# A change to a kernel

A Trainium2 kernel in raw Bass. Each change is traced through the code before it is run; then its result is given, and at the end why.

## The inputs

From the reference program:

~~~python
D_MODEL = 1024
BATCH = 1
SEQ = 512
DEPTH = 2
DEC_BATCH = 1
DEC_SEQ = 64
PAST_LEN = 128
CHUNK = 64
N_A = DEPTH // 2
N_B = DEPTH - N_A
RET_HEADS = 4
RET_DK = D_MODEL // RET_HEADS
RET_DV = 2 * RET_DK
RET_V = RET_HEADS * RET_DV
FOX_HEADS = 16
FOX_DH = D_MODEL // FOX_HEADS
FOX_W = FOX_HEADS * FOX_DH
D_FF = 2816
Q_BLOCK = 128
ROPE_BASE = 10000.0
EPS = 1e-6
kernel_name = "yoco_retention_fox_macaron_stream"
_drawn_inputs = setup_inputs
def setup_inputs(seed: int = 0) -> dict:
    key = jax.random.key(seed)
    ks = jax.random.split(key, 24)
    nrm = lambda k, shape, scale: jax.random.normal(k, shape, jnp.float32) * scale
    gain = lambda k, shape: 1.0 + 0.05 * jax.random.normal(k, shape, jnp.float32)
    return {
        'x_prompt': nrm(ks[0], (BATCH, SEQ, D_MODEL), 1.0),
        'x_sample': nrm(ks[1], (DEC_BATCH, DEC_SEQ, D_MODEL), 1.0),
        'state_ret': nrm(ks[2], (N_A, DEC_BATCH, RET_HEADS, RET_DK, RET_DV), 0.1),
        'cache_k': nrm(ks[3], (DEC_BATCH, PAST_LEN, FOX_HEADS, FOX_DH), 1.0),
        'cache_v': nrm(ks[4], (DEC_BATCH, PAST_LEN, FOX_HEADS, FOX_DH), 1.0),
        'cache_logf': jax.nn.log_sigmoid(3.0 + nrm(ks[5], (DEC_BATCH, PAST_LEN, FOX_HEADS), 1.0)),
        'ffn1_g': gain(ks[6], (DEPTH, D_MODEL)),
        'ffn1_w_in': nrm(ks[7], (DEPTH, D_MODEL, 2 * D_FF), D_MODEL ** -0.5),
        'ffn1_w_out': nrm(ks[8], (DEPTH, D_FF, D_MODEL), D_FF ** -0.5),
        'mix_g': gain(ks[9], (DEPTH, D_MODEL)),
        'ffn2_g': gain(ks[10], (DEPTH, D_MODEL)),
        'ffn2_w_in': nrm(ks[11], (DEPTH, D_MODEL, 2 * D_FF), D_MODEL ** -0.5),
        'ffn2_w_out': nrm(ks[12], (DEPTH, D_FF, D_MODEL), D_FF ** -0.5),
        'ret_w_in': nrm(ks[13], (N_A, D_MODEL, 2 * D_MODEL + 2 * RET_V), D_MODEL ** -0.5),
        'ret_gn_g': gain(ks[14], (N_A, RET_V)),
        'ret_w_out': nrm(ks[15], (N_A, RET_V, D_MODEL), RET_V ** -0.5),
        'kv_g': gain(ks[16], (D_MODEL,)),
        'fox_w_kvf': nrm(ks[17], (D_MODEL, 2 * FOX_W + FOX_HEADS), D_MODEL ** -0.5),
        'fox_b_f': jnp.linspace(1.0, 5.0, FOX_HEADS, dtype=jnp.float32) + nrm(ks[18], (FOX_HEADS,), 0.1),
        'fox_w_q': nrm(ks[19], (N_B, D_MODEL, FOX_W), D_MODEL ** -0.5),
        'fox_w_out': nrm(ks[20], (N_B, FOX_W, D_MODEL), FOX_W ** -0.5),
        'final_g': gain(ks[21], (D_MODEL,)),
    }
def setup_inputs(seed=0):
    import zlib
    import numpy as np
    out = dict(_drawn_inputs(seed))
    spreads = {}
    factors = {'state_ret': 6.378, 'cache_logf': 4.347}
    for name, (base, spread) in spreads.items():
        noise = np.random.default_rng([zlib.crc32(name.encode()), seed]).standard_normal(out[name].shape)
        drawn = base * np.exp(spread * noise) if base else spread * noise
        out[name] = __import__('jax').numpy.asarray(drawn.astype(out[name].dtype))
    for name, factor in factors.items():
        out[name] = (out[name] * factor).astype(out[name].dtype)
    return out
~~~

## The kernel

This version passes the check below. Parts that the changes do not touch are left out, as marked.

~~~python
from contextlib import ExitStack
import numpy as np
import concourse.bass as bass
from concourse import mybir
F32 = mybir.dt.float32
F32R = mybir.dt.float32r
BF16 = mybir.dt.bfloat16
I32 = mybir.dt.int32
ALU = mybir.AluOpType
ACT = mybir.ActivationFunctionType
AX_X = mybir.AxisListType.X
P = 128
D = 1024
KD = D // P
TP, TS = 512, 64
T = TP + TS
TA = T // 2
# ... lines 18 to 28 left out
EPS = 1e-6
RAW, SPLIT = 4, 2
# ... lines 31 to 40 stand in the diff
SUMS = [S1, DIF, S2, S4]
TT = 5
ROWS = [P, P, P, P, TS]
# ... lines 44 to 48 left out
S_PLACE = ({3: (2, 0), 2: (3, 0), 0: (3, 384), 1: (6, 0)}, {3: (4, 0), 2: (5, 0), 0: (5, 384), 1: (7, 0)})
# ... lines 50 to 54 left out
PT_PLACE = (((2, 0), (3, 0), (6, 0)), ((4, 0), (5, 0), (6, 256)))
# ... lines 56 to 58 left out
S_BANK_RET = [5, 7, 4, 6, 5]
# ... lines 60 to 69 left out
C_COS, C_SIN, C_ID, C_TRI, C_TRIS = 0, T, 2 * T, 2 * T + P, 2 * T + 2 * P
C_QDEC = C_TRIS + TS
C_KDEC = C_QDEC + HEADS * TS
# ... lines 73 to 99 left out
def encoder(nc, A, O):
    sections, group0 = [], {}
    def ffn_sections(name):
        for part, (j0, n) in enumerate(FF_PARTS):
# ... lines 104 to 112 left out
    first, units_of, blocks, following, at = {}, {}, {}, {}, 0
# ... lines 114 to 128 left out
    def done(g):
        return g - g // KF
    fhi_at = {}
    def comes(g, products):
        for i in products:
            fhi_at[g, i] = len(fhi_at) + 1
# ... lines 135 to 141 stand in the diff
            for a in more:
                comes(a, (G11, DIF))
            comes(g, (U22,))
            for a in more:
                comes(a, (S2,))
            comes(g, (S4,))
# ... lines 148 to 162 left out
    with ExitStack() as ctx:
# ... lines 164 to 185 left out
        nv, ny, nt = [sb("fixed", n, [P, TT]) for n in ("nv", "ny", "nt")]
        place["sums"] = place["fixed"]
        dg = sb("fixed", "dg", [P, T])
# ... lines 189 to 201 left out
        ident = const[:, C_ID:C_ID + P]
        for region in ("ffn", "ret", "kv", "fox", "io"):
            place[region] = place["fixed"]
        acth = sb("ffn", "acth", [P, KD, T], F32R)
        actl = sb("ffn", "actl", [P, KD, T], F32R)
        place["tail"] = place["ffn"]
        u2, u4 = [sb("ffn", n, [P, 2, TA]) for n in ("u2", "u4")]
        place["entry"] = place["ffn"]
        gate = sb("ffn", "gate", [P, 2, T])
# ... lines 211 to 213 left out
        up = sb("ffn", "up", [P, 2, T])
        mix = sb("ffn", "mix", [P, 2, 3, TA])
        xmh = sb("ffn", "xmh", [P, QUADS, 3, TA], F32R)
        xml = sb("ffn", "xml", [P, QUADS, 3, TA], F32R)
# ... lines 218 to 289 left out
        ps = ctx.enter_context(nc.psum_tensor("ps", [P, 8, 512], F32))
# ... lines 291 to 303 left out
        made = [sem(f"made_{n}") for n in names]
        seeded1 = sem("seeded1")
        seeded2 = sem("seeded2")
# ... lines 307 to 309 left out
        u2_ready = sem("u2_ready")
# ... lines 311 to 313 left out
        up_ready = sem("up_ready")
# ... lines 315 to 326 left out
        x_in = [sem(f"x_in{i}") for i in range(4)]
        masks_ready = sem("masks_ready")
        setup = sem("setup")
        gt_ready = sem("gt_ready")
        gains_ready = sem("gains_ready")
        xt_ready = sem("xt_ready")
        h0_act = sem("h0_act")
        h0_dve = sem("h0_dve")
# ... lines 335 to 342 left out
        newton = sem("newton")
        diag_ready = sem("diag_ready")
        spread = sem("spread")
        rstd_ready = sem("rstd_ready")
# ... lines 347 to 453 left out
        def sums_at(g, i):
            return 4 * (done(g) - 1) + SUMS.index(i) + 1
# ... lines 456 to 458 left out
            return spare(5 + t // 2)[:, DK * (t % 2):DK * (t % 2) + DK]
# ... lines 460 to 466 stand in the diff
        def squares_in(norm, j):
            return ssq if j == 0 else (sq, dg)[j % 2]
        def squared_at(norm, j):
            return KD * norm + j + 1
        def added_at(norm, j):
            return (KD - 1) * norm + j
        @block.sync
        def _(sp):
            def load(u, s, src, kt):
                g = closing.get(u - u % 4, None) if isinstance(u, int) else None
                if g is not None:
                    sp.wait_ge(factor_ready[U22 if u % 2 else G12], done(g - 2 + u % 4 // 2))
# ... lines 479 to 481 left out
            def load_pair(g, row, src):
                s = (2 * g + row) % RAW
                units = next((opening[a] for a in (g, g - 1) if a in opening), None)
                if units is None and (g - 2) % KF:
                    sp.wait_ge(factor_ready[U22 if row else G12], done(g - 2))
# ... lines 487 to 493 left out
            def ffn(w_in, w_out, name):
                w_in, w_out = tiles_of(w_in), tiles_of(w_out)
                for part, (j0, n) in enumerate(FF_PARTS):
                    g0, u1 = group0[name, part], first[f"{name}_out{part}"]
                    for i in range(n):
                        for row in range(2):
                            if g0 + i >= 2:
                                load_pair(g0 + i, row, w_in[j0 + i + KF * row])
                    for j in range(KD):
                        load(u1 + j, j, w_out[j][:, j0:j0 + n, :], n)
# ... lines 504 to 507 left out
            def x_quarter(n):
                c = slice(256 * n, 256 * n + 256)
                sp.dma_start(xtok[:, 0:4, c], A["x_prompt"][0].rearrange("(i p) d -> p i d", p=P)[:, :, c]).then_inc(x_in[n], 16)
                sp.dma_start(xtok[0:TS, 4, c], A["x_sample"][0][:, c]).then_inc(x_in[n], 16)
# ... lines 512 to 610 left out
        def factor_hi(act, g, i):
            first_of_all, units = g % KF == 1, opening.get(g - (g % KF == 1))
            if g > 1:
                act.wait_ge(made[i], done(g - 1))
            if units and (i < G12 or not first_of_all):
                act.wait_ge(unit_done, units - (KD - 1 if i < G12 else 1 if i < U22 else 0))
            if first_of_all and i >= G12:
                act.wait_ge(pair_done, 2 * (g // KF) + (1 if i < U22 else 2))
            if i in SUMS:
                act.wait_ge(sums_ready, sums_at(g, i))
            else:
                act.wait_ge(pair_in[(2 * g + (i == U22)) % RAW], 16 * (g // 2 + 1))
            nc.scalar.copy(entry(wh, i), source(g, i)).then_inc(fhi_ready, 1)
        def factor_lo(dve, g, i):
            dve.wait_ge(fhi_ready, fhi_at[g, i])
            nc.vector.tensor_tensor(entry(wl, i), source(g, i), entry(wh, i).bitcast(F32), ALU.subtract) \
                .then_inc(factor_ready[i], 1)
        def weight_sums(dve, g, which):
            a11, a12, a21, a22 = [quarter(g, row, col) for row in range(2) for col in range(2)]
            s1, s3, s2, s4 = [ws[:, n, :, :] for n in range(4)]
            for i in which:
                if i == S1:
                    dve.wait_ge(pair_in[(2 * g) % RAW], 16 * (g // 2 + 1))
                    dve.wait_ge(pair_in[(2 * g + 1) % RAW], 16 * (g // 2 + 1))
                if g > 1:
                    dve.wait_ge(factor_ready[i], done(g - 1))
                if i in (S2, S4):
                    dve.wait_ge(sums_ready, sums_at(g, i) - (2 if i == S2 else 1))
                out, in0, in1, op = {S1: (s1, a21, a22, ALU.add), DIF: (s3, a11, a21, ALU.subtract),
                                     S2: (s2, s1, a11, ALU.subtract), S4: (s4, a12, s2, ALU.subtract)}[i]
                nc.vector.tensor_tensor(out, in0, in1, op).then_inc(sums_ready, 1)
        def pair_hi(act, n, row):
            g, units = KF * n, opening[KF * n]
            if units:
                act.wait_ge(unit_done, units - 1 + row)
            act.wait_ge(pair_in[(2 * g + row) % RAW], 16 * (g // 2 + 1))
            nc.scalar.copy(slot(wh, row, KD), raw[:, (2 * g + row) % RAW, :, :]).then_inc(pair_hi_ready, 1)
        def pair_lo(dve, n, row):
            g = KF * n
            dve.wait_ge(pair_hi_ready, 2 * n + row + 1)
            nc.vector.tensor_tensor(slot(wl, row, KD), raw[:, (2 * g + row) % RAW, :, :], slot(wh, row, KD).bitcast(F32),
                                    ALU.subtract).then_inc(pair_lo_ready, 1)
# ... lines 653 to 687 left out
        def _(act):
# ... lines 689 to 693 left out
            def square(norm, j):
                if j == 0 and norm:
                    act.wait_ge(msum_ready, norm)
                if j >= 3:
                    act.wait_ge(sq_added, added_at(norm, j - 2))
                nc.scalar.activation(squares_in(norm, j)[:, :], h[:, j, :], ACT.Square).then_inc(squared, 1)
# ... lines 700 to 703 left out
            def x_plain(n, j):
                if n == 3 and j >= APART:
                    act.wait_ge(unit_done, first["fox_out"] + KD)
                nc.scalar.activation(xh[:, j, :], h[:, j, :], ACT.Copy, scale=gain_of(n, j)).then_inc(xfhi_ready, 1)
            def x_apart(n, q):
                act.wait_ge(pair_done, 2 * n + 2)
                act.wait_ge(mixed, mixed_at(n, "apart", q))
                nc.scalar.activation(xh[:, q, TA:T], apart_x[:, q % 2, :], ACT.Copy, scale=gain_of(n, q)).then_inc(xfhi_ready, 1)
            def x_scaled(n, q):
                if q >= 2:
                    act.wait_ge(mixed, mixed_at(n, "sums", q - 2))
                nc.scalar.activation(scaled_x[:, q % 2, :], h[:, q, TA:T], ACT.Copy, scale=gain_of(n, q)) \
                    .then_inc(scaled_ready, 1)
# ... lines 717 to 739 stand in the diff
                    def activated(g):
                        act.wait_ge(prod_ready, g + 1)
                        nc.scalar.copy(acth[:, g - g0, :], up[:, g % 2, :]).then_inc(act_hi, 1)
# ... lines 743 to 745 left out
                    def bank(g, i):
                        return ps[:, 4 * (g % 2) + BANK[i], 0:TA]
                    def summed(g):
                        act.wait_ge(made[S1], done(g))
                        if done(g) > 2:
                            act.wait_ge(late_ready, done(g) - 2)
                        nc.scalar.copy(u4[:, g % 2, :], bank(g, S1)).then_inc(u4_ready, 1)
                    a0 = g0 + (part == 0)
                    for g in range(a0, g0 + n):
# ... lines 755 to 758 left out
                        if g > a0 or part:
                            act.wait_ge(made[G11], done(g))
                            if g >= 2:
                                act.wait_ge(gate_ready, g - 1)
                            nc.scalar.copy(bank(g, S2), bank(g, G11)).then_inc(seeded1, 1)
                        if g > a0:
                            factor_hi(act, g, G12)
                        if more:
                            factor_hi(act, g + 1, G11)
                            factor_hi(act, g + 1, DIF)
                        if g == g0 + 2 and part == 0 and entry is not None:
                            entry()
# ... lines 771 to 783 stand in the diff
                        if g > g0:
                            gated(g - 1)
# ... lines 786 to 799 left out
            def token_major(j):
# ... lines 801 to 803 left out
                nc.scalar.copy(ytok[0:TS, 4, P * j:P * j + P], ps[0:TS, 5 + 2 * (j % 2), 0:P]).then_inc(ytok_ready, 1)
# ... lines 805 to 808 left out
                act.dma_start(grow[g0:g0 + 8, :], A[name].rearrange("(k p) -> k p", p=P)).then_inc(grow_in, 16)
            act.dma_start(bf[:, :], A["fox_b_f"].rearrange("(h a) -> h a", a=1)).then_inc(const_in, 16)
# ... lines 811 to 823 stand in the diff
                    if t:
# ... lines 825 to 850 stand in the diff
                    if u is not None:
                        split_hi(act, u + 2, (u + 2) // 4, (u + 2) % 4, ret_blocks(u + 2))
                def values(t):
                    act.wait_ge(vt_done, TT * hd + t + 1)
                    nc.scalar.copy(vtok[0:ROWS[t], t, :], ps[0:ROWS[t], 4 + t % 2, :]).then_inc(vhi_ready, 1)
                    act.wait_ge(kt_done, TT * hd + t + 1)
                    at = C_KDEC + TT * hd + t
                    nc.scalar.activation(ktok[0:ROWS[t], t, :], ps[0:ROWS[t], 6 + t % 2, 0:DK], ACT.Copy,
                                         scale=const[0:ROWS[t], at:at + 1]).then_inc(khi_ready, 1)
                def decayed_hi(t):
                    act.wait_ge(masked, TT * hd + t + 1)
                    r, a, z = (P, STOFF[t], STOFF[t] + TP - P * t) if t < 4 else (TS, 1280, 1280 + TS)
                    nc.scalar.copy(sTh[0:r, a:z], sT[0:r, a:z]).then_inc(shi_ready, 1)
# ... lines 864 to 866 left out
                def rows(t):
                    act.wait_ge(o_done, TT * hd + t + 1)
                    nc.scalar.copy(otok[0:ROWS[t], t, :], ps[0:ROWS[t], O_BANK[t], :]).then_inc(otok_ready, 1)
# ... lines 870 to 894 left out
                for c in range(2):
                    act.wait_ge(sp_done, 2 * hd + c + 1)
                    nc.scalar.copy(sp_out[:, c, :], ps[:, SP_BANK[c], :]).then_inc(sp_copied, 1)
# ... lines 898 to 901 left out
                for f in range(4):
# ... lines 903 to 905 left out
                    nc.scalar.copy((ogh if hd < HEADS - 1 else ogh2)[:, f, :], ogt[:, f, :]).then_inc(ogh_ready, 1)
            for hd in range(HEADS):
                head(hd)
            for n in range(KD):
# ... lines 910 to 912 left out
                if n == KD - 1:
                    pair_hi(act, 1, 0)
                act.wait_ge(taken, RET_O[HEADS - 1] + n + 1)
                x_plain(1, n)
                square(1, n)
# ... lines 918 to 924 stand in the diff
                def take(i, s):
                    n = n0 + 4 * i + s
                    if n == 3:
                        act.wait_ge(fwp_ready, 2)
                        nc.scalar.copy(fwh[:, :, :], fwp[:, :, :]).then_inc(fwh_ready, 1)
                    if n == KD:
                        act.wait_ge(gate_step, GATE_ABS)
                        nc.scalar.activation(le[:, :], la[:, :], ACT.Exp, scale=-1.0).then_inc(exp_ready, 1)
# ... lines 933 to 949 left out
                    nc.scalar.copy(kvtok[0:TS, s % 2, 4, :], ps[0:TS, 5 + 2 * (s % 2), 0:P]).then_inc(kvtok_ready, 1)
# ... lines 951 to 966 left out
            def exp_head(t, e):
                for n, i in enumerate(S_TILES[e]):
                    if e and n == 2 and t:
                        prompt_hi(t - 1)
                    act.wait_ge(max_ready, 9 * t + MAX_ORDER.index((e, i)) + 1)
# ... lines 972 to 978 left out
            def copy_first(t, e):
                act.wait_ge(pt_done, 7 * t + 3 * e + 1)
                nc.scalar.copy(pt[:, e, 0:512], ps[:, PT_PLACE[e][0][0], :]).then_inc(first_copied, 1)
            def copy_third(t, e):
                bank, c0 = PT_PLACE[e][2]
                act.wait_ge(pt_done, 7 * t + 3 * e + 3)
                nc.scalar.copy(pt[:, e, 1024:1280], ps[:, bank, c0:c0 + 256]).then_inc(third_copied, 1)
            def copy_sample(t):
                act.wait_ge(pt_done, 7 * t + 7)
                nc.scalar.copy(pts[:, 0, :], ps[:, 7, 256:256 + P]).then_inc(pts_copied, 1)
                nc.scalar.copy(pts[0:TS, 1, :], ps[0:TS, 7, 256 + P:512]).then_inc(pts_copied, 1)
            def prompt_hi(t):
                act.wait_ge(av_done, 2 * t + 1)
                nc.scalar.copy(fox_hi(t)[:, 0:TP], ps[:, 7, :]).then_inc(foxh_ready, 1)
            def sample_hi(t):
# ... lines 994 to 996 left out
                nc.scalar.copy(fox_hi(t)[:, TP:T], sample_out(t)).then_inc(foxh_ready, 1)
# ... lines 998 to 1015 left out
            def take_fox(i, s):
# ... lines 1017 to 1023 left out
                if QUADS <= n < KD - 1:
                    x_sums(3, n - QUADS)
                    if n < APART:
                        x_scaled(3, n - QUADS + 2)
                if n == KD - 1:
                    for j in range(APART, KD):
                        x_plain(3, j)
            def first_row(eng, g, which):
                if which == 2:
# ... lines 1033 to 1039 stand in the diff
            act.wait_ge(tail_step, TAIL_STEPS)
            act.wait_ge(ytok_ready, 2 * KD)
            for t in TAIL_ACT:
                o = ytok[0:ROWS[t], t, :]
                nc.scalar.activation(o, o, ACT.Copy, scale=ty[0:ROWS[t], t:t + 1]).then_inc(y_act, 1)
        @block.vector
        def _(dve):
# ... lines 1047 to 1052 left out
            def gain_of(n, j):
                at = (G_FFN1, G_FFN2)[n % 2] + KD * (n // 2) + j
                return gains[:, at:at + 1]
            def x_plain(n, j):
                dve.wait_ge(xfhi_ready, x_at[n, "plain", j])
                nc.vector.scalar_tensor_tensor(xl[:, j, :], h[:, j, :], gain_of(n, j), xh[:, j, :].bitcast(F32),
                                               ALU.mult, ALU.subtract).then_inc(xfactor_ready, 1)
            def x_apart(n, q):
                if q >= 2:
                    dve.wait_ge(xfactor_ready, x_at[n, "apart", q - 2])
                nc.vector.tensor_tensor(apart_x[:, q % 2, :], h[:, q, TA:T], h[:, q, 0:TA], ALU.subtract).then_inc(mixed, 1)
            def x_apart_lo(n, q):
                dve.wait_ge(xfhi_ready, x_at[n, "apart", q])
                nc.vector.scalar_tensor_tensor(xl[:, q, TA:T], apart_x[:, q % 2, :], gain_of(n, q),
                                               xh[:, q, TA:T].bitcast(F32), ALU.mult, ALU.subtract).then_inc(xfactor_ready, 1)
            def x_mix(n, q):
                e, o, m = h[:, q, :], h[:, QUADS + q, :], mix[:, q % 2, :, :]
                dve.wait_ge(scaled_ready, QUADS * n + q + 1)
                if q >= 2:
                    dve.wait_ge(xfactor_ready, x_at[n, "sums", q - 2])
                nc.vector.scalar_tensor_tensor(m[:, 0, :], o[:, TA:T], gain_of(n, QUADS + q), scaled_x[:, q % 2, :],
                                               ALU.mult, ALU.subtract).then_inc(mixed, 1)
                dve.wait_ge(mixed, mixed_at(n, "sums", q) - 2)
                nc.vector.scalar_tensor_tensor(m[:, 1, :], e[:, 0:TA], gain_of(n, q), m[:, 0, :],
                                               ALU.mult, ALU.add).then_inc(mixed, 1)
                dve.wait_ge(mixed, mixed_at(n, "sums", q) - 1)
                nc.vector.scalar_tensor_tensor(m[:, 2, :], o[:, 0:TA], gain_of(n, QUADS + q), m[:, 1, :],
                                               ALU.mult, ALU.subtract).then_inc(mixed, 1)
            def x_sums(n, q):
# ... lines 1082 to 1088 stand in the diff
                    dve.wait_ge(ssx_ready, TT)
                else:
                    dve.wait_ge(msum_ready, n_norm[0] - 1)
                def step(instruction):
                    n_newton[0] += 1
                    instruction.then_inc(newton, 1)
                    dve.wait_ge(newton, n_newton[0])
                if early:
                    step(nc.vector.tensor_scalar(nv[:, :], ssx[:, :], 1.0 / D, EPS, ALU.mult, ALU.add))
                else:
                    nc.vector.tensor_scalar(nv[0:TS, 4:5], ps[0:TS, bank, 4:5], 1.0 / D, EPS, ALU.mult, ALU.add).then_inc(newton, 1)
                    n_newton[0] += 1
                    step(nc.vector.tensor_scalar(nv[:, 0:4], ps[:, bank, 0:4], 1.0 / D, EPS, ALU.mult, ALU.add))
                step(nc.vector.tensor_scalar(ny[:, :].bitcast(I32), nv[:, :].bitcast(I32), -0.5, RSQRT_SEED,
                                             ALU.mult, ALU.add))
                for _ in range(3):
# ... lines 1105 to 1111 stand in the diff
                dve.wait_ge(spread, n_norm[0])
                nc.vector.tensor_copy(rstd[:, :], pair_psum(bank)).then_inc(rstd_ready, 1)
                dve.wait_ge(rstd_ready, n_norm[0])
            def take_rstd_apart():
                dve.wait_ge(spread, n_norm[0])
                nc.vector.tensor_copy(rstd[:, TP:T], ps[:, 2, 0:TS])
                nc.vector.tensor_copy(rstd[:, 0:TP], ps[:, 7, :]).then_inc(rstd_ready, 1)
                dve.wait_ge(rstd_ready, n_norm[0])
# ... lines 1120 to 1140 left out
            def add_square(norm, j):
                dve.wait_ge(squared, squared_at(norm, j))
                if j > 1:
                    dve.wait_ge(sq_added, added_at(norm, j - 1))
                add = nc.vector.tensor_tensor(ssq[:, :], ssq[:, :], squares_in(norm, j)[:, :], ALU.add)
                add.then_inc(sq_added, 1)
            def take_last(u, j, s):
# ... lines 1148 to 1152 left out
                    dve.wait_ge(yt_done, j - 1)
                nc.vector.tensor_scalar(yT[:, j % 2, :], h[:, j, :], gains[:, G_FIN + j:G_FIN + j + 1], None, ALU.mult) \
# ... lines 1155 to 1183 stand in the diff
                    x_apart_lo(n, q)
                    if q + 2 < QUADS:
                        x_apart(n, q + 2)
                dve.wait_ge(pair_done, 2 * n + 1)
                nc.vector.tensor_tensor(gate[:, 0, :], pair_psum(0), rstd[:, :], ALU.mult).then_inc(gate_ready, 1)
            def ffn(name, gain, entry=None):
                for part, (j0, n) in enumerate(FF_PARTS):
                    g0, u1 = group0[name, part], first[f"{name}_out{part}"]
                    def bank(g, i):
                        return ps[:, 4 * (g % 2) + BANK[i], 0:TA]
                    def late(g):
                        dve.wait_ge(made[DIF], done(g))
                        dve.wait_ge(u4_ready, done(g))
# ... lines 1197 to 1200 left out
                    def early(g):
                        dve.wait_ge(made[U22], done(g))
                        dve.wait_ge(u2_ready, done(g))
                        nc.vector.tensor_tensor(up[:, g % 2, 0:TA], bank(g, U22), u2[:, g % 2, :], ALU.add) \
                            .then_inc(up_ready, 1)
                    def gates(g):
                        dve.wait_ge(made[G12], done(g))
                        dve.wait_ge(made[S4], done(g))
# ... lines 1209 to 1213 left out
                    def gated(g):
                        dve.wait_ge(silu_ready, g + 1)
                        dve.wait_ge(up_ready, g + 1)
# ... lines 1217 to 1222 left out
                    a0 = g0 + (part == 0)
# ... lines 1224 to 1260 left out
                    def take_out(i, s):
# ... lines 1262 to 1266 left out
                        if part == LAST:
                            norm = {"ffn1_0": 0, "ffn2_0": 2, "ffn1_1": 3}[name]
                            if j:
                                x_tile(j - 1, gain)
                            if j > 1:
                                add_square(norm, j - 1)
                            if j == KD - 1:
                                x_tile(j, gain)
                                add_square(norm, j)
                    section(dve, f"{name}_out{part}", split_lo, take_out, lead=lead_lo)
# ... lines 1277 to 1298 stand in the diff
            nc.vector.tensor_copy(trib[:, :], const[:, C_TRI:C_TRI + P]).then_inc(masks_ready, 1)
            nc.vector.tensor_copy(trisb[:, :], const[:, C_TRIS:C_TRIS + TS]).then_inc(masks_ready, 1)
            def head(hd):
# ... lines 1302 to 1339 left out
                def keys(t):
# ... lines 1341 to 1345 left out
                    at = C_KDEC + TT * hd + t
# ... lines 1347 to 1361 left out
                def gated(f):
                    at = G_GN + 4 * hd + f
# ... lines 1364 to 1402 left out
                for t in range(TT):
                    nc.vector.bn_aggr(mv[0:ROWS[t], t, :], bst[0:ROWS[t], t, :]).then_inc(gn_step, 1)
# ... lines 1405 to 1443 left out
            nc.vector.memset(mv[:, :, :], 1.0).then_inc(setup, 1)
            for hd in range(HEADS):
                head(hd)
            for n in range(KD):
# ... lines 1448 to 1453 left out
                if n:
                    x_plain(1, n - 1)
                if n > 1:
                    add_square(1, n - 1)
            x_plain(1, KD - 1)
            pair_lo(dve, 1, 1)
# ... lines 1460 to 1466 stand in the diff
            n_gate = [1]
# ... lines 1468 to 1555 left out
            def max_heads(t):
                dve.wait_ge(keys_in[t % 2], 16 * KEY_LOADS * (t // 2 + 1))
                for e, i in MAX_ORDER:
                    dve.wait_ge(qk_done, 7 * t + S_SCORED[e][i])
                    bank, c0 = S_PLACE[e][i]
# ... lines 1561 to 1614 left out
            def take_fox(i, s):
# ... lines 1616 to 1626 left out
                if n == KD - 1:
                    for j in range(APART, KD):
                        x_plain(3, j)
            def first_row(eng, g, which):
                if which == 2:
                    pair_lo(eng, 3, 0)
            section(dve, "fox_out", split_lo, take_fox, lead=first_row)
# ... lines 1634 to 1640 stand in the diff
                n_tail[0] += 1
                instruction.then_inc(tail_step, 1)
# ... lines 1643 to 1654 left out
            for t in TAIL_DVE:
                o = ytok[0:ROWS[t], t, :]
                nc.vector.tensor_scalar(o, o, ty[0:ROWS[t], t:t + 1], None, ALU.mult).then_inc(y_dve, 1)
        @block.gpsimd
        def _(pool):
# ... lines 1660 to 1690 left out
            def decayed_queries(hd):
# ... lines 1692 to 1694 left out
                for c in range(2):
                    at = C_QDEC + TS * hd
                    nc.gpsimd.tensor_tensor(qd[:, c, :], qk[:, c, TP:T], const[:, at:at + TS], ALU.mult).then_inc(qd_ready, 1)
# ... lines 1698 to 1744 left out
        def _(pe):
# ... lines 1746 to 1772 left out
            def sum_partitions(bank=4):
                n_norm[0] += 1
                pe.wait_ge(sq_added, (KD - 1) * (n_norm[0] - 1))
                for t in range(TT):
                    mm = nc.tensor.matmul(ps[0:ROWS[t], bank, t:t + 1], ssq[:, P * t:P * t + ROWS[t]], ones[:, 0:1],
                                          start=True, stop=True)
                mm.then_inc(msum_ready, 1)
            def spread_rstd(k, bank=4):
                if k == SPREAD_AT:
                    pe.wait_ge(diag_ready, TT * n_norm[0])
# ... lines 1783 to 1785 left out
            def spread_apart(g):
                pe.wait_ge(up_ready, g + 1)
                pe.wait_ge(diag_ready, TT * n_norm[0])
                nc.tensor.matmul(ps[:, 2, 0:TS], ones[:, :], dg[:, TP:T], start=True, stop=True)
                nc.tensor.matmul(ps[:, 7, :], ones[:, :], dg[:, 0:TP], start=True, stop=True).then_inc(spread, 1)
            def factor_block(b, i, q):
# ... lines 1792 to 1799 left out
                if q == QUADS - 1:
                    mm.then_inc(made[i], 1)
            def block_product(n, g, b, i, arrives=False):
                pe.wait_ge(factor_ready[i], g - n)
                if not (isinstance(g, int) and g < 2):
                    if i == G11:
                        pe.wait_ge(gate_ready, g - 1)
                    if i == DIF:
                        pe.wait_ge(up_ready, g - 1)
                if i == S2 or i == G12 and arrives:
                    pe.wait_ge(seeded1, g - n)
                if i == S1:
                    pe.wait_ge(seeded2, g - n)
# ... lines 1813 to 1837 left out
            def factors(name, part, norm=False, turn=None, midway=None):
                n, g0, groups = FFNS.index(name), group0[name, part], FF_PARTS[part][1]
                units = opening[g0]
                if part == 0:
                    plain_pair(n, units, norm, turn, midway)
                    if name == "ffn1_1":
# ... lines 1844 to 1852 stand in the diff
                    for i in (G11, DIF, S2, G12, S1):
                        block_product(n, g0, 0, i)
# ... lines 1855 to 1861 left out
            def settled(name, part, u):
                g = group0[name, part] + FF_PARTS[part][1]
                if u < 4:
                    pe.wait_ge(gate_ready, g - 1 + u // 2)
                    pe.wait_ge(up_ready, g - 1 + u // 2)
# ... lines 1867 to 1896 left out
            def ffn(name, norm=True, arrives=None, midway=None):
                for part, (j0, n) in enumerate(FF_PARTS):
                    factors(name, part, norm and part == 0, arrives if part == 0 else None, midway if part == 0 else None)
                    n0 = n_act[0]
                    n_act[0] += n
                    if name == "ffn2_1" and part == LAST:
                        last_out(f"{name}_out{part}", n0, n)
                    else:
                        units(f"{name}_out{part}", acth, actl, lambda k: pe.wait_ge(act_ready, n0 + k + 1),
                              lambda j: settled(name, part, j))
            pe.wait_ge(ident_in, 16)
            pe.wait_ge(grow0_in, 16)
            nc.tensor.transpose(ps[:, 0, 0:G_MIX], grow[0:G_MIX, :], ident[0:G_MIX, 0:G_MIX]).then_inc(gt_ready, 1)
# ... lines 1910 to 1926 stand in the diff
                    turn_x(QUADS + k)
            pe.wait_ge(setup, 3)
            ffn("ffn1_0", arrives=turn_ahead)
            def head(hd):
# ... lines 1931 to 1956 left out
                def scores(t):
                    bank = S_BANK_RET[t]
                    if t == 4:
                        pe.wait_ge(masked, TT * hd + 1)
                    else:
                        pe.wait_ge(vtok_ready if bank < 6 else ktok_ready, TT * hd + (5 if bank % 2 == 0 else 4))
# ... lines 1963 to 1975 left out
                def turned(f):
                    if f >= 2:
                        pe.wait_ge(ogt_ready, 8 * hd + 2 * (f - 1))
                    for t in range(TT):
                        r = ROWS[t]
                        out = ps[:, 6 + f % 2, P * t:P * t + P] if t < 4 else ps[:, 4 + f % 2, 0:TS]
                        mm = nc.tensor.transpose(out, otok[0:r, t, P * f:P * f + P], ident[0:r, 0:r])
                    mm.then_inc(ot_done, 1)
# ... lines 1984 to 2040 left out
                turned(2)
                turned(3)
                if hd == HEADS - 1:
                    for n in range(KD):
                        output(n, hd)
            for hd in range(HEADS):
                head(hd)
            ffn("ffn2_0", midway=lambda: sum_partitions(6))
            def by_token(n, s):
                pe.wait_ge(taken, first["k"] + n + 1)
                if not (isinstance(n, int) and n < 2):
                    pe.wait_ge(kvtok_ready, 2 * (n - 1))
                for t in range(TT):
                    r = ROWS[t]
                    out = ps[:, 4 + 2 * (s % 2), P * t:P * t + P] if t < 4 else ps[0:TS, 5 + 2 * (s % 2), 0:P]
                    mm = nc.tensor.transpose(out, kvt[:, s % 2, P * t:P * t + r], ident)
# ... lines 2057 to 2121 left out
            def scores(t):
# ... lines 2123 to 2129 left out
                for order, masks in zip(S_ORDER, MASK_ORDER):
                    for e, i in order:
                        r = slice(TS * e, TS * e + TS)
                        bank, c0 = S_PLACE[e][i]
                        nc.tensor.matmul(ps[:, bank, c0:c0 + KEYS[i]], qT[r, t % 4, P * i:P * i + P], kTp[r, b, 0:KEYS[i]],
                                         start=True, stop=False)
                    for e, i in masks:
                        bank, c0 = S_PLACE[e][i]
# ... lines 2138 to 2151 left out
            def turn_weights(t, e):
                pe.wait_ge(p_ready, 3 * t + e + 1)
                for n, blocks_n in enumerate(PT_BLOCKS):
                    bank, c0 = PT_PLACE[e][n]
# ... lines 2156 to 2226 left out
            pe.wait_ge(fox_ready, 2 * PAIRS)
            blocks_of(FU, 0, fox_hi, fox_lo, KD - 1, KD)
            blocks_of(FU + 1, 2, fox_hi, fox_lo, 5, KD)
            for n in range(2, KD):
                unit(FU + n, n % 4, KD, fox_hi, fox_lo, ring=DEEP)
            ffn("ffn2_1", midway=lambda: sum_partitions(6))
_INS = ["x_prompt", "x_sample", "state_ret", "cache_k", "cache_v", "cache_logf", "ffn1_g", "ffn1_w_in", "ffn1_w_out",
        "mix_g", "ffn2_g", "ffn2_w_in", "ffn2_w_out", "ret_w_in", "ret_gn_g", "ret_w_out", "kv_g", "fox_w_kvf",
        "fox_b_f", "fox_w_q", "fox_w_out", "final_g"]
_OUTS = [("y_prompt", (1, TP, D)), ("y_sample", (1, TS, D)), ("state_ret_prompt", (1, 1, HEADS, DK, DV)),
         ("k_prompt", (1, TP, FOX_HEADS, 64)), ("v_prompt", (1, TP, FOX_HEADS, 64)), ("logf_prompt", (1, TP, FOX_HEADS)),
# ... lines 2238 to 2252 left out
~~~

## The check

Each version is built for the chip and then run in the instruction-level simulator with its race detector on. The run must end, and the outputs must be finite and agree with the reference within bounds. A version can fail by a data race, a semaphore race, a deadlock, NaN or inf, wrong values, a read of memory that it has not written, or a refusal by the build. The simulator fills memory that was never written with NaN and refuses most reads of bytes that still belong to an earlier tile.

## Change 1, to the kernel above

~~~diff
--- before.py
+++ after.py
@@ -31,10 +31,12 @@
 DEEP = 4
 SPREAD_AT = 6
 TAIL_STEPS = 13
+X_SLOTS = (2, 3, 1)
 FFNS = ("ffn1_0", "ffn2_0", "ffn1_1", "ffn2_1")
 QUADS = KD // 2
 G11, DIF, S2, G12, S1, U22, S4 = range(7)
 FACTORS = 7
+OPEN_ORDER = ((G11, G12, S2, DIF, S1),) * 2 + ((G11, DIF, S2, G12, S1),) * 2
 ENTRY = [4, 5, 6, 0, 1, 2, 3]
 RING = 7
 BANK = [0, 2, 1, 0, 3, 2, 3]
@@ -135,7 +137,7 @@
     for (name, part), g0 in group0.items():
         last = g0 + FF_PARTS[part][1] - 1
         a0 = g0 + (part == 0)
-        comes(a0, (G11, DIF, S2, G12, S1) if part else (G11, G12, S2, DIF, S1))
+        comes(a0, OPEN_ORDER[FFNS.index(name)] if part == 0 else OPEN_ORDER[-1])
         for g in range(a0, last + 1):
             more = (g + 1,) if g < last else ()
             comes(g, (S1, G12) if g > a0 else ())
@@ -460,7 +462,7 @@
         def sT_low(a, z):
             return sTl[:, a:z]
         def x_slot(j):
-            return ps[:, :, :].rearrange("p b c -> p (b c)")[:, 1024 * (2 + j % 2):1024 * (2 + j % 2) + T]
+            return ps[:, :, :].rearrange("p b c -> p (b c)")[:, 1024 * X_SLOTS[j % 3]:1024 * X_SLOTS[j % 3] + T]
         def apart(eng):
             eng.wait_ge(setup, 1)
         rstds = {"ffn1_0": 1, "ffn2_0": 3, "ffn1_1": 4, "ffn2_1": 6}
@@ -717,23 +719,41 @@
             def x_sums(n, q):
                 act.wait_ge(mixed, mixed_at(n, "sums", q))
                 nc.scalar.copy(xmh[:, q, :, :], mix[:, q % 2, :, :]).then_inc(xfhi_ready, 1)
-            def enter(n, pairs):
+            def diagonals(norm):
+                act.wait_ge(newton, 12 * norm - 1)
+                for t in range(TT):
+                    nc.scalar.activation(dg[:, P * t:P * t + ROWS[t]], ident[:, 0:ROWS[t]], ACT.Copy, scale=ny[:, t:t + 1]) \
+                        .then_inc(diag_ready, 1)
+            def enter(n, pairs, norm=None, between=lambda at: None):
                 g = KF * n + 1
-                factor_hi(act, g, G11)
+                late = len(pairs) == QUADS
+                if not late:
+                    factor_hi(act, g, G11)
                 for q in pairs:
+                    between(q)
+                    if late and q == 1:
+                        factor_hi(act, g, G11)
+                    if late and q == 3:
+                        factor_hi(act, g, G12)
                     x_sums(n, q)
                     if q + 2 < QUADS:
                         x_scaled(n, q + 2)
-                for i in (G12, S2, DIF, S1):
+                for i in (S2, DIF, S1) if late else OPEN_ORDER[n][1:]:
                     factor_hi(act, g, i)
                 act.wait_ge(pair_done, 2 * n + 2)
                 nc.scalar.copy(up[:, 0, :], pair_psum(2)).then_inc(up_ready, 1)
-                x_apart(n, 0)
-                x_apart(n, 1)
                 act.wait_ge(made[G11], done(g))
                 nc.scalar.copy(ps[:, 4 + BANK[S2], 0:TA], ps[:, 4 + BANK[G11], 0:TA]).then_inc(seeded1, 1)
-                x_apart(n, 2)
-                x_apart(n, 3)
+                if norm is not None:
+                    diagonals(norm)
+                for q in range(QUADS):
+                    x_apart(n, q)
+                act.wait_ge(made[S2], done(g))
+                act.wait_ge(rstd_ready, rstds[FFNS[n]])
+                if g > 1:
+                    act.wait_ge(up_ready, g - 1)
+                nc.scalar.copy(ps[:, 4 + BANK[S1], 0:TA], ps[:, 4 + BANK[S2], 0:TA]).then_inc(seeded2, 1)
+                nc.scalar.copy(u2[:, g % 2, :], ps[:, 4 + BANK[S2], 0:TA]).then_inc(u2_ready, 1)
             def ffn(name, gain, entry=None):
                 for part, (j0, n) in enumerate(FF_PARTS):
                     g0, u1 = group0[name, part], first[f"{name}_out{part}"]
@@ -771,13 +791,12 @@
                         if g >= g0 + 2:
                             activated(g - 2)
                         factor_hi(act, g, U22)
-                        act.wait_ge(made[S2], done(g))
-                        if g >= 2:
-                            act.wait_ge(up_ready, g - 1)
-                        if g == a0 and part == 0:
-                            act.wait_ge(rstd_ready, rstds[name])
-                        nc.scalar.copy(bank(g, S1), bank(g, S2)).then_inc(seeded2, 1)
-                        nc.scalar.copy(u2[:, g % 2, :], bank(g, S2)).then_inc(u2_ready, 1)
+                        if g > a0 or part:
+                            act.wait_ge(made[S2], done(g))
+                            if g >= 2:
+                                act.wait_ge(up_ready, g - 1)
+                            nc.scalar.copy(bank(g, S1), bank(g, S2)).then_inc(seeded2, 1)
+                            nc.scalar.copy(u2[:, g % 2, :], bank(g, S2)).then_inc(u2_ready, 1)
                         if more:
                             factor_hi(act, g + 1, S2)
                         factor_hi(act, g, S4)
@@ -811,13 +830,12 @@
             act.wait_ge(gt_ready, 1)
             nc.scalar.copy(gains[:, 0:G_MIX], ps[:, 0, 0:G_MIX]).then_inc(gains_ready, 1)
             act.wait_ge(gains_ready, 1)
-            def turned(j):
-                if j % 2 == 0:
-                    act.wait_ge(xt_ready, j + 1)
-                    nc.scalar.copy(h[:, j, :], x_slot(j)).then_inc(h0_act, 1)
-                    act.wait_ge(h0_act, j // 2 + 1)
-                else:
-                    act.wait_ge(h0_dve, j // 2 + 1)
+            def copied(j):
+                act.wait_ge(xt_ready, j + 1)
+                nc.scalar.copy(h[:, j, :], x_slot(j)).then_inc(h0_act, 1)
+            def rounded(j):
+                act.wait_ge(h0_dve if j % 2 else h0_act, j // 2 + 1)
+                x_plain(0, j)
             def squares(t0, t1):
                 for t in range(t0, t1):
                     r = ROWS[t]
@@ -825,26 +843,34 @@
                         act.wait_ge(ssx_ready, t)
                     nc.scalar.activation(sqx[0:r, :], xtok[0:r, t, :], ACT.Square, accum_out=ssx[0:r, t:t + 1]) \
                         .then_inc(ssx_ready, 1)
-            def both(j):
-                turned(j)
-                x_plain(0, j)
-            both(0)
+            copied(0)
+            rounded(0)
+            copied(2)
             pair_hi(act, 0, 0)
-            both(1)
+            rounded(1)
+            rounded(2)
+            copied(4)
             act.wait_ge(gt_ready, 2)
             nc.scalar.copy(gains[:, G_MIX:], ps[:, 0, G_MIX:G_ALL]).then_inc(gains_ready, 1)
-            both(2)
+            rounded(3)
             pair_hi(act, 0, 1)
-            for j in range(3, KD):
-                both(j)
+            rounded(4)
+            copied(6)
+            rounded(5)
+            rounded(6)
             x_scaled(0, 0)
+            rounded(7)
             x_scaled(0, 1)
-            for n in range(4):
-                act.wait_ge(x_in[n], 32)
-            act.wait_ge(setup, 3)
-            act.wait_ge(gains_ready, 2)
-            squares(0, TT)
-            enter(0, range(QUADS))
+            def squared_rows(at):
+                if at == 0:
+                    for n in range(4):
+                        act.wait_ge(x_in[n], 32)
+                    act.wait_ge(setup, 3)
+                    act.wait_ge(gains_ready, 2)
+                    squares(0, 2)
+                else:
+                    squares(at + 1, at + 2)
+            enter(0, range(QUADS), 1, squared_rows)
             ffn("ffn1_0", G_MIX)
             def head(hd):
                 def ahead(u):
@@ -918,7 +944,7 @@
                 if n in (2, 3):
                     x_scaled(1, n - 2)
             pair_hi(act, 1, 1)
-            enter(1, range(QUADS))
+            enter(1, range(QUADS), 3)
             act.wait_ge(sp_stored, 16 * HEADS)
             ffn("ffn2_0", G_KV)
             def take_kv(n0):
@@ -1033,7 +1059,7 @@
                     pair_hi(eng, 3, 0)
             section(act, "fox_out", split_hi, take_fox, lead=first_row)
             pair_hi(act, 3, 1)
-            enter(3, (3,))
+            enter(3, (3,), 6)
             ffn("ffn2_1", None)
             for j in range(KD - 2, KD):
                 token_major(j)
@@ -1082,7 +1108,7 @@
                 dve.wait_ge(xfhi_ready, x_at[n, "sums", q])
                 nc.vector.tensor_tensor(xml[:, q, :, :], mix[:, q % 2, :, :], xmh[:, q, :, :].bitcast(F32),
                                         ALU.subtract).then_inc(xfactor_ready, 1)
-            def token_rstd(bank=4):
+            def token_rstd(bank=4, diagonals=True):
                 n_norm[0] += 1
                 early = n_norm[0] == 1
                 if early:
@@ -1105,7 +1131,7 @@
                     step(nc.vector.tensor_tensor(nt[:, :], ny[:, :], ny[:, :], ALU.mult))
                     step(nc.vector.scalar_tensor_tensor(nt[:, :], nt[:, :], -0.5, nv[:, :], ALU.mult, ALU.mult))
                     step(nc.vector.scalar_tensor_tensor(ny[:, :], nt[:, :], 1.5, ny[:, :], ALU.add, ALU.mult))
-                for t in range(TT):
+                for t in range(TT if diagonals else 0):
                     nc.vector.tensor_scalar(dg[:, P * t:P * t + ROWS[t]], ident[:, 0:ROWS[t]], ny[:, t:t + 1], None, ALU.mult) \
                         .then_inc(diag_ready, 1)
             def take_rstd(bank=4):
@@ -1155,29 +1181,38 @@
                     .then_inc(y_ready, 1)
             def enter(n, pairs, roots=None):
                 g = KF * n + 1
-                for at, q in enumerate(pairs):
-                    x_mix(n, q)
-                    if at == 0:
-                        weight_sums(dve, g, (S1, DIF, S2))
-                    else:
-                        x_sums(n, q - 1)
-                    if at == 1:
-                        factor_lo(dve, g, G11)
-                if len(pairs) < 2:
-                    if not pairs:
-                        weight_sums(dve, g, (S1, DIF, S2))
+                if len(pairs) == QUADS:
+                    x_mix(n, 0)
+                    weight_sums(dve, g, (S1, DIF, S2))
+                    x_mix(n, 1)
+                    x_sums(n, 0)
                     factor_lo(dve, g, G11)
-                if roots is not None:
+                    x_mix(n, 2)
+                    x_sums(n, 1)
+                    weight_sums(dve, g, (S4,))
+                    factor_lo(dve, g, G12)
+                    x_mix(n, 3)
+                    x_sums(n, 2)
+                    factor_lo(dve, g, S2)
+                    x_sums(n, 3)
+                    factor_lo(dve, g, DIF)
                     roots()
-                if pairs:
-                    x_sums(n, pairs[-1])
-                weight_sums(dve, g, (S4,))
-                factor_lo(dve, g, G12)
-                factor_lo(dve, g, S2)
-                factor_lo(dve, g, DIF)
+                else:
+                    for q in pairs:
+                        x_mix(n, q)
+                    weight_sums(dve, g, (S1, DIF, S2))
+                    factor_lo(dve, g, G11)
+                    for q in pairs:
+                        x_sums(n, q)
+                    factor_lo(dve, g, DIF)
+                    if roots is not None:
+                        roots()
+                    factor_lo(dve, g, S2)
+                    weight_sums(dve, g, (S4,))
+                    factor_lo(dve, g, G12)
+                factor_lo(dve, g, S1)
                 if roots is not None:
                     take_rstd_apart()
-                factor_lo(dve, g, S1)
                 x_apart(n, 0)
                 x_apart(n, 1)
                 for q in range(QUADS):
@@ -1277,22 +1312,29 @@
             nc.vector.memset(ones[:, :], 1.0).then_inc(setup, 1)
             nc.vector.memset(nv[:, :], 1.0).then_inc(setup, 1)
             nc.vector.memset(ssx[:, :], 1.0).then_inc(setup, 1)
-            def turned(j):
-                if j % 2:
-                    dve.wait_ge(xt_ready, j + 1)
-                    nc.vector.tensor_copy(h[:, j, :], x_slot(j)).then_inc(h0_dve, 1)
-                    dve.wait_ge(h0_dve, j // 2 + 1)
-                else:
-                    dve.wait_ge(h0_act, j // 2 + 1)
+            def copied(j):
+                dve.wait_ge(xt_ready, j + 1)
+                nc.vector.tensor_copy(h[:, j, :], x_slot(j)).then_inc(h0_dve, 1)
+            def subtracted(j):
+                dve.wait_ge(h0_dve if j % 2 else h0_act, j // 2 + 1)
+                x_plain(0, j)
+            copied(1)
             dve.wait_ge(gains_ready, 1)
-            for j in range(KD):
-                turned(j)
-                x_plain(0, j)
-                if j in (0, 2):
-                    pair_lo(dve, 0, j // 2)
+            subtracted(0)
+            copied(3)
+            pair_lo(dve, 0, 0)
+            subtracted(1)
+            subtracted(2)
+            copied(5)
+            subtracted(3)
+            pair_lo(dve, 0, 1)
+            subtracted(4)
+            copied(7)
+            for j in range(5, KD):
+                subtracted(j)
             dve.wait_ge(gains_ready, 2)
             dve.wait_ge(h0_act, QUADS)
-            enter(0, range(QUADS), token_rstd)
+            enter(0, range(QUADS), lambda: token_rstd(diagonals=False))
             ffn("ffn1_0", G_MIX)
             dve.wait_ge(const_in, 16 * 3)
             nc.vector.tensor_copy(idb[:, :], ident).then_inc(masks_ready, 1)
@@ -1460,7 +1502,7 @@
             add_square(1, KD - 1)
             dve.wait_ge(sn_stored, 16 * HEADS)
             dve.wait_ge(unit_done, RET_O[HEADS - 1] + 1)
-            enter(1, range(QUADS), lambda: token_rstd(6))
+            enter(1, range(QUADS), lambda: token_rstd(6, False))
             ffn("ffn2_0", G_KV)
             nc.vector.memset(fwp[:, :, :], 0.0).then_inc(fwp_ready, 1)
             nc.vector.memset(zt[:, :], 0.0).then_inc(gate_step, 1)
@@ -1634,7 +1676,7 @@
             pair_lo(dve, 3, 1)
             add_square(4, KD - 1)
             nc.vector.memset(tv[:, :], 1.0).then_inc(tail_step, 1)
-            enter(3, (3,), lambda: token_rstd(6))
+            enter(3, (3,), lambda: token_rstd(6, False))
             ffn("ffn2_1", None)
             n_tail = [1]
             def tail(instruction):
@@ -1844,9 +1886,9 @@
                         pe.wait_ge(kvtok_ready, 4 * KD)
                     for bank in {"ffn1_0": (5,), "ffn1_1": (5, 7)}.get(name, ()):
                         nc.tensor.matmul(ps[:, bank, 0:TA], xh[:, 0, 0:P], xh[:, 0, 0:TA], start=True, stop=True)
-                    for i in (G11, G12, S2, DIF, S1):
+                    for i in OPEN_ORDER[n]:
                         block_product(n, g0 + 1, 1, i, True)
-                        if i == G11 and norm:
+                        if i == (DIF if n < 2 else S2) and norm:
                             spread_apart(g0)
                 else:
                     pe.wait_ge(taken, units - 2)
@@ -1910,17 +1952,18 @@
             def turn_x(j):
                 if j % 2 == 0:
                     pe.wait_ge(x_in[j // 2], 32)
-                if j >= 2:
-                    pe.wait_ge(h0_dve if j % 2 else h0_act, (j - 2) // 2 + 1)
+                if j >= 3:
+                    pe.wait_ge(h0_act if j % 2 else h0_dve, (j - 3) // 2 + 1)
                 for t in range(TT):
                     r = ROWS[t]
                     mm = nc.tensor.transpose(x_slot(j)[:, P * t:P * t + r], xtok[0:r, t, P * j:P * j + P], ident[0:r, 0:r])
                 mm.then_inc(xt_ready, 1)
-            for j in range(4):
+            for j in range(3):
                 turn_x(j)
             pe.wait_ge(grow_in, 16 * 5)
             pe.wait_ge(gains_ready, 1)
             nc.tensor.transpose(ps[:, 0, 0:G_ALL], grow[:, :], ident[0:G_ALL, 0:G_ALL]).then_inc(gt_ready, 1)
+            turn_x(3)
             pe.wait_ge(gains_ready, 2)
             def turn_ahead(k):
                 if k < QUADS:
~~~

### Trace

1. The hunks, in the diff's order.
   - Constants: `X_SLOTS = (2, 3, 1)` and `OPEN_ORDER`, one product order per FFN.
   - `comes(a0, ...)` takes the order from `OPEN_ORDER`, which moves `fhi_at`.
   - `x_slot(j)` has three PSUM slots instead of two.
   - ACT `enter`: new `diagonals` (`dg`, `ny`, `newton`, `diag_ready`), a `between` hook, another order of `factor_hi`, and seeded2/u2 moved in.
   - ACT `ffn`: the seeded2/u2 block is guarded by `g > a0 or part`.
   - ACT opening: `turned`/`both` become `copied`/`rounded`, and squares are spread over `enter`.
   - ACT callers pass norms 1, 3, 6.
   - DVE `token_rstd` may skip the diagonals.
   - DVE `enter` is reordered, with `roots()` after `factor_lo(DIF)`.
   - DVE opening is split in the same way, and its callers pass False.
   - PE: products follow `OPEN_ORDER[n]`; `spread_apart` follows DIF (n < 2) or S2.
   - PE `turn_x`: it waits on tile j-3; three turns, the second gains transpose, then `turn_x(3)`.

2. Order of the opening factors. For n = 0, 1 the late branch of ACT issues G11 at q = 1, G12 at q = 3, then S2, DIF, S1. `OPEN_ORDER[0]` is (G11, G12, S2, DIF, S1). For n = 3, ACT issues G11, then `OPEN_ORDER[3][1:]` = DIF, S2, G12, S1. The counts in `fhi_at` agree. The call for n = 2 is left out.

3. `x_slot`. Bases are 2048, 3072 and 1024 elements, so the slots are banks 4-5, 6-7 and 2-3. A tile of T = 576 columns stays inside its two banks. j = 0, 1, 2, 3 use banks 4-5, 6-7, 2-3, 4-5. Does `turn_x(3)` wait for the reader of tile 0? j is odd, so it waits for `h0_act` at 0 // 2 + 1 = 1, the copy of tile 0. `turn_x(4)` waits for `h0_dve` 1 (tile 1), and `turn_x(5)` for `h0_act` 2 (tile 2). These reuse waits are right. The gains transposes use bank 0, which no slot touches.

4. The opening as PE runs it:
   - `turn_x(0)`, `turn_x(1)`, `turn_x(2)`: `xt_ready` reaches 3.
   - `pe.wait_ge(grow_in, 16 * 5)` and `pe.wait_ge(gains_ready, 1)`, then the second transpose, `gt_ready` = 2.
   - `turn_x(3)`: `xt_ready` = 4.
   - `pe.wait_ge(gains_ready, 2)`.
   - Only then `pe.wait_ge(setup, 3)` and `ffn("ffn1_0", arrives=turn_ahead)`, whose hook calls `turn_x(QUADS + k)`, so tile 4 is the first turned there.

5. The opening as ACT runs it:
   - The first gains copy makes `gains_ready` = 1.
   - `copied(0)` waits for `xt_ready` 1; `h0_act` = 1. `rounded(0)` passes.
   - `copied(2)` waits for `xt_ready` 3; `h0_act` = 2. `pair_hi(act, 0, 0)` waits for weights only.
   - `rounded(1)` waits for `h0_dve` 1, which DVE gives in `copied(1)` at `xt_ready` 2. `rounded(2)` waits for `h0_act` 2 and passes.
   - `copied(4)` executes `act.wait_ge(xt_ready, j + 1)`, that is `xt_ready` >= 5.
   - After it come `act.wait_ge(gt_ready, 2)` and the copy with `.then_inc(gains_ready, 1)`, the second increment.

6. Can `xt_ready` reach 5 while ACT stands at `copied(4)`? Its fifth increment is the last transpose of `turn_x(4)`. PE reaches that call only past `pe.wait_ge(gains_ready, 2)`. The second increment of `gains_ready` sits on ACT behind `copied(4)`. PE therefore holds at `gains_ready` 1 of 2 and ACT at `xt_ready` 4 of 5. The hunk on PE is contiguous from `def turn_x` to `def turn_ahead`, so no unseen line lies between `turn_x(3)` and the wait. The removed ACT order made the second gains copy right after `both(1)`, before any read of tile 4, and so had no such cycle.

7. Could DVE break the cycle? DVE does `copied(1)`, waits for `gains_ready` 1, then `subtracted(0)`, `copied(3)` at `xt_ready` 4, `pair_lo(dve, 0, 0)`, `subtracted(1)`, `subtracted(2)`. `copied(5)` then waits for `xt_ready` 6. It increments neither semaphore of the cycle and stops as well. The two printed gains copies, both on ACT, are the only increments of `gains_ready` seen, and their counts match the waits for 1 and 2. The Trainium skill's PSUM page describes the ScalarE and VectorE queues as strict FIFO, so the gains copy cannot pass the blocked tile copy.

8. `diagonals`. The early `token_rstd` gives 1 + 1 + 9 = 11 increments of `newton`, a later one 2 + 1 + 9 = 12. After norm k the total is 12k - 1: 11, 35 and 71 for norms 1, 3 and 6. The wait `12 * norm - 1` is exact. The operand `scale=ny[:, t:t + 1]` is a [P, 1] pointer in SBUF, legal for ACTIVATE. Does ACT overwrite `dg` while DVE still adds a square from it? The root steps of the later norms come behind `msum_ready`, which PE raises after `sq_added`, so the last reader is done.

9. Bank 7 in `enter`. `spread_apart` writes banks 2 and 7, DVE reads both and raises `rstd_ready`, and ACT waits for `rstd_ready` before it copies into 4 + BANK[S1] = 7. PE's S1 waits for `seeded2`. That chain closes.

10. Bank 6 in `enter(1, ...)` and `enter(3, ...)`. `sum_partitions(6)` leaves the sums in columns 0 to 4 of bank 6, and `token_rstd(6, False)` reads them. DIF writes bank 4 + BANK[DIF] = 6, columns 0 to TA. Formerly `roots()` ran before `factor_lo(dve, g, DIF)`, so `factor_ready[DIF]` covered that read, and for n = 1 PE also passed `diag_ready` before DIF. Now `factor_lo(dve, g, DIF)` comes first, then `roots()`, and `spread_apart` follows DIF. The printed waits of `block_product` for DIF are `factor_ready[DIF]` and `up_ready` g - 1, neither after the read. No printed line orders PE's write after DVE's read. The remaining lines of `factor_block` are left out. For n = 0 the roots read `ssx` in SBUF, so the exposure starts at ffn2_0.

11. Weighing. The cycle of steps 4 to 6 is met in the first tiles, before any FFN product, and holds on every schedule: PE waits for the second gains copy, ACT waits for tile 4 before making it. The apparent bank 6 race of step 10 lies a whole FFN and the retention block later, and execution never gets there. The forecast is a deadlock in the opening.

Verdict before the run: it deadlocks (chance of passing: 2 in 100).

### Result

The version deadlocked.

~~~text
DeadlockException: Deadlock detected!
simulate(): machine quiescent with 17 timeline(s) still parked — deadlock:
  core 0 I-1207: parked on SemWait { wait: SyncWait { sync_type: semaphore, id: 154, ant_name: Some("xt_ready"), wait_mode: sem_ge_imm, wait_value: Some(5), wait_reg: None }, receive_overhead_ns: 8 }
  core 0 I-12135: parked on SemWait { wait: SyncWait { sync_type: semaphore, id: 140, ant_name: Some("unit_done"), wait_mode: sem_ge_imm, wait_value: Some(24), wait_reg: None }, receive_overhead_ns: 8 }
  core 0 I-12403: parked on SemWait { wait: SyncWait { sync_type: semaphore, id: 153, ant_name: Some("gains_ready"), wait_mode: sem_ge_imm, wait_value: Some(2), wait_reg: None }, receive_overhead_ns: 12 }
  core 0 I-173: parked on SemWait { wait: SyncWait { sync_type: semaphore, id: 127, ant_name: Some("pair_lo_ready"), wait_mode: sem_ge_imm, wait_value: Some(2), wait_reg: None }, receive_overhead_ns: 0 }
[cut]
~~~

## Trying a fix

Steps 4 to 6 found this fault. I-1207, parked on `xt_ready` 5, is `copied(4)` on ACT; I-12403, on `gains_ready` 2, is PE before `turn_x(4)`. The message is cut. The repair copies the gains first and also gives step 10's bank 6 read its missing order.

~~~diff
--- before.py
+++ after.py
@@ -850,7 +850,7 @@
             rounded(1)
             rounded(2)
-            copied(4)
             act.wait_ge(gt_ready, 2)
             nc.scalar.copy(gains[:, G_MIX:], ps[:, 0, G_MIX:G_ALL]).then_inc(gains_ready, 1)
+            copied(4)
             rounded(3)
             pair_hi(act, 0, 1)
@@ -1888,4 +1888,6 @@
                         nc.tensor.matmul(ps[:, bank, 0:TA], xh[:, 0, 0:P], xh[:, 0, 0:TA], start=True, stop=True)
                     for i in OPEN_ORDER[n]:
+                        if i == DIF and norm:
+                            pe.wait_ge(newton, 12 * n_norm[0] - 11)
                         block_product(n, g0 + 1, 1, i, True)
                         if i == (DIF if n < 2 else S2) and norm:
~~~

`gt_ready` 2 needs only `gains_ready` 1, so PE gets past its wait and turns tile 4. For norms 3 and 6 the new waits are 25 and 61, the counts after both bank 6 reads; norm 1 waits for 1. Those steps need no opening product, so no cycle is seen. The main risk is `plain_pair`, left out: `pair_lo(dve, 0, 1)` now follows `copied(5)`, and slot banks 2-3 meet the second row's products. Chance of passing: 75 in 100.

The patched version passed the check.

The run confirms that the patched version finishes with right values; it was not run on a chip. The first hunk cures the deadlock; the gains block could also stand right after `copied(2)`. The forecast's "needs only `gains_ready` 1" is false: `grow_in` 80 and three turns are needed too. The second hunk, not tested alone, rests on left-out lines of `factor_block`. It gives up DIF's overlap with the first root steps, needlessly for norm 1.

## Why change 1 failed

The deciding rule comes from the code: one engine runs its waits in program order, so an increment behind a blocked wait is never made. The replaced ScalarE order made the gains copy right after `both(1)`, before any wait for a tile that TensorE turns only behind that copy.

A chip would hang too: the Trainium skill's page on hangs names unsatisfiable semaphore waits as a cause, and the ScalarE queue is strict FIFO.

The trace in hindsight. Steps 4 to 6 decided it, and they hold.

Recounted: slot bases 2048, 3072 and 1024, the reuse waits of tiles 3, 4 and 5, and `newton` totals 11, 35 and 71.

Step 10 rested partly on the left-out lines of `factor_block`, and the first run does not settle it, since it stops earlier. The patched version passed with a wait there: `newton` 25 and 61 are reached only after both reads of bank 6, before DIF may write that bank. So whether the race was real stays open.

To carry over. When a change moves a wait ahead of other work on one engine, check that the increments the wait counts can be made without an increment that the same engine gives only later in its own order.
